# A change to a kernel

A Trainium2 kernel in raw Bass. Each change is traced through the code before it is run; then its result is given, and at the end why.

## The inputs

From the reference program:

~~~python
D_MODEL = 1024
BATCH = 1
SEQ = 512
DEPTH = 1
D_MIX = D_MODEL
D_A = D_MIX // 2
A_GROUPS = 4
A_DH = D_A // A_GROUPS
A_CHUNK = 128
D_B = D_MIX - D_A
B_HEADS = 8
B_DH = D_B // B_HEADS
B_BLOCK = 256
B_TOPK = 3
B_QCHUNK = 64
D_IN_PROJ = 2 * D_A + 3 * D_B
D_PLE = 256
N_GROUPS = 4
EXP_PER_GROUP = 8
N_EXPERTS = N_GROUPS * EXP_PER_GROUP
D_FF_EXP = 256
TOP_K_EXP = 2
MOE_TCHUNK = 2048
EPS = 1e-6
NEG = -1e30
kernel_name = "hymba_gmlp_moba_hiermoe_block"
_drawn_inputs = setup_inputs
def setup_inputs(seed: int = 0) -> dict:
    key = jax.random.key(seed)
    ks = jax.random.split(key, 24)
    f = jnp.float32
    nrm = lambda k, shape, s: jax.random.normal(k, shape, f) * s
    gain = lambda k, shape: 1.0 + 0.05 * jax.random.normal(k, shape, f)
    L = DEPTH
    return {
        "x": jax.random.normal(ks[0], (BATCH, SEQ, D_MODEL), f),
        "p": jax.random.normal(ks[1], (DEPTH, BATCH, SEQ, D_PLE), f),
        "g_mix": gain(ks[2], (L, D_MODEL)),
        "w_in": nrm(ks[3], (L, D_MODEL, D_IN_PROJ), D_MODEL ** -0.5),
        "g_v_a": gain(ks[4], (L, D_A)),
        "w_s": nrm(ks[5], (L, A_GROUPS, A_CHUNK, A_CHUNK), A_CHUNK ** -0.5),
        "b_s": 1.0 + 0.1 * jax.random.normal(ks[6], (L, A_GROUPS, A_CHUNK), f),
        "g_q": gain(ks[7], (L, B_DH)),
        "g_k": gain(ks[8], (L, B_DH)),
        "g_out_a": gain(ks[9], (L, D_A)),
        "g_out_b": gain(ks[10], (L, D_B)),
        "w_out": nrm(ks[11], (L, D_MIX, D_MODEL), D_MIX ** -0.5),
        "g_ffn": gain(ks[12], (L, D_MODEL)),
        "w_group": nrm(ks[13], (L, D_MODEL, N_GROUPS), D_MODEL ** -0.5),
        "w_expert": nrm(ks[14], (L, D_MODEL, N_EXPERTS), D_MODEL ** -0.5),
        "w_gate_e": nrm(ks[15], (L, N_EXPERTS, D_MODEL, D_FF_EXP), D_MODEL ** -0.5),
        "w_up_e": nrm(ks[16], (L, N_EXPERTS, D_MODEL, D_FF_EXP), D_MODEL ** -0.5),
        "w_down_e": nrm(ks[17], (L, N_EXPERTS, D_FF_EXP, D_MODEL), D_FF_EXP ** -0.5),
        "g_ple": gain(ks[18], (L, D_MODEL)),
        "w_ple": nrm(ks[19], (L, D_PLE, D_MODEL), D_PLE ** -0.5),
        "w_ple_gate": nrm(ks[20], (L, D_MODEL, D_MODEL), D_MODEL ** -0.5),
    }
def setup_inputs(seed=0):
    import zlib
    import numpy as np
    out = dict(_drawn_inputs(seed))
    spreads = {}
    factors = {'g_ple': 8.0}
    for name, (base, spread) in spreads.items():
        noise = np.random.default_rng([zlib.crc32(name.encode()), seed]).standard_normal(out[name].shape)
        drawn = base * np.exp(spread * noise) if base else spread * noise
        out[name] = __import__('jax').numpy.asarray(drawn.astype(out[name].dtype))
    for name, factor in factors.items():
        out[name] = (out[name] * factor).astype(out[name].dtype)
    return out
~~~

## The kernel

This version passes the check below. Parts that the changes do not touch are left out, as marked.

~~~python
import concourse.bass as bass
from concourse import mybir
from contextlib import ExitStack
F32 = mybir.dt.float32
BF16 = mybir.dt.bfloat16
I32 = mybir.dt.int32
U32 = mybir.dt.uint32
ALU = mybir.AluOpType
ACT = mybir.ActivationFunctionType
AX = mybir.AxisListType
P = 128
S = 512
D = 1024
NT = S // P
KD = D // P
DA = 512
GA = 4
H, DH = 8, 64
E, FF = 32, 256
NG, EPG = 4, 8
BLK = 64
RING = 6
NPAIR = E // 2
PAIRS = 2 * S
NR = NPAIR + (PAIRS - 1) // BLK + 2
N_SMALL = 13
EPS = 1e-6
NEG = -1e30
BIG = 3e38
MAGIC = float(0x5F3759DF)
def hybrid_layer(nc, x, p, g_mix, w_in, g_v_a, w_s, b_s, g_q, g_k, g_out_a, g_out_b, w_out, g_ffn,
                 w_group, w_expert, w_gate_e, w_up_e, w_down_e, g_ple, w_ple, w_ple_gate, out):
    x_v = x[0].rearrange("(t p) d -> t p d", p=P)
    out_v = out[0].rearrange("(t p) d -> t p d", p=P)
# ... lines 35 to 37 left out
    wple_v = w_ple[0].rearrange("(k p) n -> p k n", p=P)
    wpg_v = w_ple_gate[0].rearrange("(p k) n -> p (k n)", k=KD)
    gate_v = w_gate_e[0].rearrange("e (p k) f -> e p (k f)", k=KD)
    up_v = w_up_e[0].rearrange("e (p k) f -> e p (k f)", k=KD)
    down_v = w_down_e[0].rearrange("e (c p) d -> e p c d", p=P)
    hn_dram = nc.dram_tensor("hn_rows", [S, D], F32, kind="Internal").ap()
    y_dram = nc.dram_tensor("y_rows", [PAIRS, D], F32, kind="Internal").ap()
    y_v = y_dram.rearrange("(k t p) d -> t p k d", k=2, p=P)
    ctx = ExitStack()
    with ctx:
        def sb(name, shape, dt=F32):
            return ctx.enter_context(nc.sbuf_tensor(name, shape, dt))
        def sem(name):
            return ctx.enter_context(nc.semaphore(name))
        h = sb("h", [P, NT, D])
        mem = sb("mem", [P, 3 * 12288 + 8960])
        slots = [mem[:, n * 6144:(n + 1) * 6144].rearrange("p (a b) -> p a b", a=3) for n in range(RING)]
        a1 = mem[:, 12288:24576]
        a2 = mem[:, 24576:36864]
        work = mem[:, 36864:]
        xnT = a1[:, 0:4096].rearrange("p (k t) -> p k t", k=KD)
        qTz = a1[:, 0:4096].rearrange("p (h t) -> p h t", h=H)
# ... lines 60 to 62 left out
        hnT = a1[:, 8192:12288].rearrange("p (k t) -> p k t", k=KD)
        win = a2[:, 0:8192].rearrange("p (b k n) -> p b k n", b=2, k=KD)
        wout = a2[:, 0:8192].rearrange("p (k n) -> p k n", k=KD)
        kT = a2[:, 8192:10240].rearrange("p (j t) -> p j t", j=4)
        v_b = a2[:, 10240:12288].rearrange("p (t n) -> p t n", t=NT)
        wple = a2[:, 8192:10240].rearrange("p (k n) -> p k n", k=2)
        p_sb = a2[:, 10240:11264].rearrange("p (t n) -> p t n", t=NT)
        pT = a2[:, 11264:12288].rearrange("p (k t) -> p k t", k=2)
        chunks = (u_a, v_a, q_b, k_b, v_b)
        yT = work[:, 0:4096].rearrange("p (k t) -> p k t", k=8)
        pW = work[:, 0:4096].rearrange("p (t n) -> p t n", t=NT)
        probs = work[:, 4096:6144].rearrange("p (i k) -> p i k", i=NT)
        PT = work[:, 6144:8704].rearrange("p (b c q) -> p b c q", b=2, c=10)
        xs = work[:, 6144:8192].rearrange("p (b d) -> p b d", b=2)
        junk = work[:, 5120:6144]
        sqs = work[:, 4096:4608]
        wsT = work[:, 4608:5120].rearrange("p (g t) -> p g t", g=GA)
        wsb = work[:, 8192:8704].rearrange("p (g s) -> p g s", g=GA)
        xg = work[:, 4096:5120]
        xgT = work[:, 5120:6144].rearrange("p (k s) -> p k s", k=KD)
        ysb = work[:, 6144:7168]
        sil = work[:, 8192:8448].rearrange("p (b f) -> p b f", b=2)
        act = work[:, 8448:8704].rearrange("p (b f) -> p b f", b=2)
        aT = work[:, 8704:8960].rearrange("p (b f) -> p b f", b=2)
        wpg = a1[:, 0:8192].rearrange("p (k n) -> p k n", k=KD)
        yg = [a2[:, b * 2048:(b + 1) * 2048].rearrange("p (k d) -> p k d", k=2) for b in range(2)]
        hpT = a2[:, 4096:6144].rearrange("p (b k t) -> p b k t", b=2, k=KD)
        sg = a2[:, 6144:7168].rearrange("p (b n) -> p b n", b=2)
        gva = sb("gva", [P, DA])
        ident = sb("ident", [P, P])
# ... lines 93 to 103 left out
        ssn = sb("ssn", [P, 3, 32])
        rsn = sb("rsn", [P, 3, 32])
        ssab = sb("ssab", [P, 2, NT])
        rsab = sb("rsab", [P, 2, NT])
        rt = sb("rt", [P, 32])
        mx = sb("mx", [P, H * NT])
        nmx = sb("nmx", [P, H * NT])
        rsum = sb("rsum", [P, H * NT])
        rrec = sb("rrec", [P, H * NT])
        scratch = a2[:, 0:4096]
        used = [0]
        def tmp(*shape, rows=P, dt=F32):
            n, at = 1, used[0]
            for d in shape:
                n *= d
            used[0] += n
            assert used[0] <= 4096
            v = scratch[0:rows, at:at + n]
            if dt is not F32:
                v = v.bitcast(dt)
            names = "abc"[:len(shape)]
            return v.rearrange(f"p ({' '.join(names)}) -> p {' '.join(names)}", **dict(zip(names, shape)))
        lgT = tmp(S, rows=NG + E)
        lg = tmp(NT, NG + E)
        r4 = tmp(NT, 4)
        oh_g = tmp(NT, NG)
# ... lines 130 to 140 left out
        chunks_of = tmp(E)
        nr = tmp(NPAIR)
        incl = tmp(NPAIR)
        base = tmp(NPAIR)
        z0 = tmp(E)
        Ri = tmp(NT, E, dt=I32)
# ... lines 147 to 152 left out
        ohs = tmp(2 * NT, P)
        ohb = tmp(2 * NT, NR)
        tbl = tmp(NR)
        tb2 = tmp(NR)
        regf = tmp(49)
        Mb = sb("Mb", [P, NT, E], BF16)
        cw = sb("cw", [P, 2, NT])
        gidx = sb("gidx", [P, NR], U32)
        sidx = sb("sidx", [P, NR], U32)
        gcol = sb("gcol", [P, 1], U32)
        scol = sb("scol", [P, 1], U32)
        regs = sb("regs", [P, 49], I32)
        rowv = sb("rowv", [P, 2, NT])
        n64 = sb("n64", [P, EPG])
        odd64 = sb("odd64", [P, NPAIR, 2])
        first = sb("first", [P, EPG])
        slf = sb("slf", [P, P])
        ps = [ctx.enter_context(nc.psum_tensor(f"ps{i}", [P, 512], F32)) for i in range(8)]
# ... lines 171 to 175 left out
        ld_ple = sem("ld_ple")
        ld_gu = [sem(f"ld_gu{b}") for b in range(RING)]
        ld_down = [sem(f"ld_down{b}") for b in range(RING)]
        ld_wpg = sem("ld_wpg")
        ld_xg = sem("ld_xg")
        ld_yg = [sem(f"ld_yg{b}") for b in range(2)]
        st_hn = [sem(f"st_hn{b}") for b in range(2)]
        st_y = sem("st_y")
        st_out = sem("st_out")
# ... lines 185 to 216 left out
        sb_read = sem("sb_read")
        wo_done = sem("wo_done")
        h_ready = sem("h_ready")
        lgt_done = sem("lgt_done")
# ... lines 221 to 230 left out
        pp_ready = sem("pp_ready")
        pw_done = sem("pw_done")
        pw_ready = sem("pw_ready")
        xgt_done = sem("xgt_done")
        xgt_ready = sem("xgt_ready")
        gu_done = sem("gu_done")
        sil_ready = sem("sil_ready")
        act_ready = sem("act_ready")
        at_done = sem("at_done")
        at_ready = sem("at_ready")
        block_done = sem("block_done")
        ysb_ready = sem("ysb_ready")
        h2_ready = sem("h2_ready")
        pg_done = sem("pg_done")
        sg_ready = sem("sg_ready")
        sg_used = sem("sg_used")
        out_ready = sem("out_ready")
        dve_step = sem("dve_step")
        pool_step = sem("pool_step")
        column_ready = sem("column_ready")
        ORDER = [2, 3, 1, 4, 0]
        block = ctx.enter_context(nc.Block())
        @block.sync
        def _(sp):
            def load_expert(slot, gate, up, down):
                sp.dma_start(slots[slot][:, 0], gate).then_inc(ld_gu[slot], 16)
                sp.dma_start(slots[slot][:, 1], up).then_inc(ld_gu[slot], 16)
                sp.dma_start(slots[slot][:, 2].rearrange("p (c d) -> p c d", c=2), down).then_inc(ld_down[slot], 16)
            def load_static(e):
                load_expert(e % RING, gate_v[e], up_v[e], down_v[e])
            def load_at(slot, e):
                load_expert(slot, gate_v[bass.ds(e, 1)].rearrange("a p n -> p (a n)"),
                            up_v[bass.ds(e, 1)].rearrange("a p n -> p (a n)"),
                            down_v[bass.ds(e, 1)].rearrange("a p c d -> p (a c) d"))
            for t in range(NT):
                sp.dma_start(h[:, t], x_v[t]).then_inc(ld_x[t], 16)
            for n in range(2):
                sp.dma_start(win[:, n], win_v[:, :, ORDER[n] * 512:ORDER[n] * 512 + 512]).then_inc(ld_win[n], 16)
            load_static(0)
            load_static(1)
            for n in range(2, 5):
                sp.wait_ge(proj_done, NT * (n - 1))
                sp.dma_start(win[:, n % 2], win_v[:, :, ORDER[n] * 512:ORDER[n] * 512 + 512])\
                    .then_inc(ld_win[n % 2], 16)
            for b, n in ((1, 3), (0, 4)):
                sp.wait_ge(proj_done, NT * (n + 1))
                sp.dma_start(wout[:, 4 * b:4 * b + 4], wout_v[:, 4 * b:4 * b + 4]).then_inc(ld_wout[b], 16)
            sp.wait_ge(pv_done, H)
            sp.dma_start(wple, wple_v).then_inc(ld_ple, 16)
            sp.dma_start(p_sb, p_v).then_inc(ld_ple, 16)
            sp.wait_ge(yat_done, NT)
            load_static(2)
            for t in range(NT):
                sp.wait_ge(xs_ready[1], t + 1)
                sp.dma_start(hn_dram[t * P:t * P + P], xs[:, t % 2]).then_inc(st_hn[t % 2], 16)
            sp.wait_ge(lgt_done, 1)
            load_static(3)
            sp.wait_ge(idx_ready, 1)
            load_static(4)
            sp.wait_ge(pw_done, 2 * NT)
            load_static(5)
            with sp.Fori(0, 4) as i:
                for s in range(3):
                    used_at = sp.value_load(regs[0:1, bass.ds(3 * i + (NPAIR + s), 1)], min_val=2, max_val=2 * NR)
                    sp.wait_ge(block_done, used_at + 2)
                    for w in range(2):
                        sp.wait_ge(ld_gu[(2 * s + w - 1) % RING], 32 * i + (64 if s + w else 32))
                        load_at(2 * s + w, 6 * i + (6 + 2 * s + w))
            for q in (NPAIR - 4, NPAIR - 3):
                used_at = sp.value_load(regs[0:1, NPAIR + q:NPAIR + q + 1], min_val=2, max_val=2 * NR)
                sp.wait_ge(block_done, used_at + 2)
                if q == NPAIR - 4:
                    for w in range(2):
                        sp.wait_ge(ld_gu[(E - 3 + w) % RING], 32 * ((E - 3 + w) // RING + 1))
                        load_static(E - 2 + w)
                else:
                    sp.dma_start(wpg, wpg_v.rearrange("p (k n) -> p k n", k=KD)).then_inc(ld_wpg, 16)
            rounds = sp.value_load(regs[0:1, 48:49], min_val=NPAIR, max_val=NR - 2)
            sp.wait_ge(st_y, 16 * rounds)
            for t in range(NT):
                if t >= 2:
                    sp.wait_ge(h2_ready, 2 * (t - 1))
                sp.dma_start(yg[t % 2], y_v[t]).then_inc(ld_yg[t % 2], 16)
            for t in range(NT):
                sp.wait_ge(out_ready, t + 1)
                sp.dma_start(out_v[t], h[:, t]).then_inc(st_out, 16)
            sp.wait_ge(st_out, 16 * NT)
        @block.gpsimd
        def _(pool):
            steps = [0]
            def link(ins):
                steps[0] += 1
                ins.then_inc(pool_step, 1)
                pool.wait_ge(pool_step, steps[0])
            link(pool.memset(ident[:, :], 0.0))
            link(pool.affine_select(out=ident[:, :], in_=ident[:, :], compare_op=ALU.not_equal, fill=1.0, base=0,
                                    pattern=[[-1, P]], channel_multiplier=1))
            link(pool.memset(causal[:, :], 0.0))
            link(pool.affine_select(out=causal[:, :], in_=causal[:, :], compare_op=ALU.is_ge, fill=NEG, base=0,
                                    pattern=[[-1, P]], channel_multiplier=1))
            link(pool.memset(ones_b[:, :], 1.0))
            link(pool.affine_select(out=earlier[:, :], in_=ones_b[:, :], compare_op=ALU.is_gt, fill=0.0, base=0,
                                    pattern=[[1, P]], channel_multiplier=-1))
            for dst, pattern, first_value, mult in ((rowv, [[S, 2], [P, NT]], 1, 1), (n64, [[BLK, EPG]], 0, 0),
                                                    (odd64, [[0, NPAIR], [BLK, 2]], 0, 0),
                                                    (first, [[-1, EPG]], EPG, 0), (slf, [[1, P]], 0, 0)):
                link(pool.iota(dst[:], pattern=pattern, base=first_value, channel_multiplier=mult,
                               allow_small_or_imprecise_dtypes=True))
            pool.memset(ones1[:, :], 1.0).then_inc(consts, 1)
            pool.wait_ge(ws_ready, 1)
            pool.affine_select(out=wsT, in_=wsT, compare_op=ALU.is_ge, fill=0.0, base=0,
                               pattern=[[0, GA], [1, P]], channel_multiplier=-1).then_inc(ws_ready, 1)
            pool.wait_ge(ws_ready, 2)
            pool.wait_ge(proj_done, 5 * NT)
            pool.memset(qTz[64:128].rearrange("p (j b) t -> p j b t", b=2)[:, :, 0], 0.0).then_inc(qz_zero, 1)
            pool.wait_ge(qz_zero, 1)
            pool.memset(qTz[0:64].rearrange("p (j b) t -> p j b t", b=2)[:, :, 1], 0.0).then_inc(qz_zero, 1)
            pool.wait_ge(idx_ready, 1)
            for b in range(2):
                pool.wait_ge(st_hn[b], 32)
            rounds = pool.value_load(regs[0:1, 48:49], min_val=NPAIR, max_val=NR - 2)
            pool.indirect_dma_start(out=xg, out_offset=None, in_=hn_dram,
                                    in_offset=bass.IndirectOffsetOnAxis(ap=gidx[:, 0:1], axis=0)).then_inc(ld_xg, 16)
            pool.wait_ge(xgt_done, 2)
            pool.indirect_dma_start(out=xg, out_offset=None, in_=hn_dram,
                                    in_offset=bass.IndirectOffsetOnAxis(ap=gidx[:, 1:2], axis=0)).then_inc(ld_xg, 16)
            with pool.Fori(0, rounds) as r:
                pool.wait_ge(xgt_done, 2 * r + 4)
                pool.tensor_copy(gcol[:, :], gidx[:, bass.ds(r + 2, 1)]).then_inc(column_ready, 1)
                pool.wait_ge(column_ready, 1)
                pool.sem_clear(column_ready)
                pool.indirect_dma_start(out=xg, out_offset=None, in_=hn_dram,
                                        in_offset=bass.IndirectOffsetOnAxis(ap=gcol[:, :], axis=0))\
                    .then_inc(ld_xg, 16)
                pool.wait_ge(ysb_ready, 2 * r + 4)
                pool.tensor_copy(scol[:, :], sidx[:, bass.ds(r, 1)]).then_inc(column_ready, 1)
                pool.wait_ge(column_ready, 1)
                pool.sem_clear(column_ready)
                pool.indirect_dma_start(out=y_dram, out_offset=bass.IndirectOffsetOnAxis(ap=scol[:, :], axis=0),
                                        in_=ysb, in_offset=None, bounds_check=PAIRS - 1, oob_is_err=False)\
                    .then_inc(st_y, 16)
        @block.tensor
        def _(pe):
            mm = nc.tensor.matmul
            def transposes_of_tile(k, t, bank=None):
                pe.wait_ge(xs_ready[k], t + 1)
                back = 2 if k == 0 else 1
                if t >= back:
                    pe.wait_ge(nT_ready[k], t - back + 1)
                rows = xs[:, t % 2].rearrange("p (a k) -> p k a", k=KD)
                bank = 2 * (t % 2) if k == 0 else 4
                for j in range(KD):
                    last = nc.tensor.transpose(ps[bank + j // 4][:, j % 4 * P:j % 4 * P + P], rows[:, j], ident[:, :])
                last.then_inc(xt_done[k], 1)
            pe.wait_ge(consts, 1)
            def project(n, t):
                m = n * NT + t
                if n == 0:
                    pe.wait_ge(nT_ready[0], t + 1)
                if t == 0 or n == 0:
                    pe.wait_ge(ld_win[n % 2], 16 * (n // 2 + 1))
                if m >= 2:
                    pe.wait_ge(proj_ev, m - 1)
                for k in range(KD):
                    last = mm(ps[4 + m % 2][:, :], xnT[:, k, t * P:t * P + P], win[:, n % 2, k],
                              start=(k == 0), stop=(k == KD - 1))
                last.then_inc(proj_done, 1)
# ... lines 398 to 430 left out
            def scores(hh, i):
                n = hh * NT + i
                if hh:
                    pe.wait_ge(exp_done, n - NT + 1)
                mm(ps[i][:, 0:(i + 1) * P], qTz[:, hh, i * P:i * P + P], kT[:, hh // 2, 0:(i + 1) * P],
                   start=True, stop=True).then_inc(s_done, 1)
# ... lines 437 to 475 left out
            def squares_of_y_b():
                pe.wait_ge(ysq_ready, 4)
                for t in range(NT):
                    for j in range(4):
                        last = mm(ps[6][:, t:t + 1], ysq[:, j, t * P:t * P + P], ones1[:, :],
                                  start=(j == 0), stop=(j == 3))
                last.then_inc(sb_done, 1)
# ... lines 483 to 485 left out
            def output_rows(t):
                for half in range(2):
                    n = 2 * t + half
                    if n >= 2:
                        pe.wait_ge(h_ready, n - 1)
                    if n == 0:
                        pe.wait_ge(exp_done, H * NT)
                    for w in range(2):
                        for k in range(4):
                            last = mm(ps[2 * (n % 2) + w][:, :], yT[:, 4 * w + k, t * P:t * P + P],
                                      wout[:, 4 * w + k, half * 512:half * 512 + 512], start=(k == 0), stop=(k == 3))
                    last.then_inc(wo_done, 1)
            pe.wait_ge(yb_ready, 4)
            for t in range(NT):
                output_rows(t)
                if t == 0:
                    squares_of_y_b()
                else:
                    transposes_of_tile(1, t - 1)
            pe.wait_ge(ld_ple, 32)
            def embedding(t):
                pe.wait_ge(pp_ready, t + 1)
                for half in range(2):
                    n = 2 * t + half
                    if n >= 2:
                        pe.wait_ge(pw_ready, n - 1)
                    for k in range(2):
                        last = mm(ps[n % 2][:, :], pT[:, k, t * P:t * P + P], wple[:, k, half * 512:half * 512 + 512],
                                  start=(k == 0), stop=(k == 1))
                    last.then_inc(pw_done, 1)
            for t in range(NT):
                if t:
# ... lines 518 to 532 left out
            pe.wait_ge(h_ready, 2 * NT)
            embedding(0)
            pe.wait_ge(mb_ready, 1)
            for t in range(NT):
                for t2 in range(t + 1):
                    mm(ps[5][:, t * E:t * E + E], (earlier if t2 == t else ones_b)[:, :], Mb[:, t2],
                       start=(t2 == 0), stop=(t2 == t))
            for t2 in range(NT):
                last = mm(ps[5][:, NT * E:NT * E + E], ones_b[:, :], Mb[:, t2], start=(t2 == 0), stop=(t2 == NT - 1))
            last.then_inc(rank_done, 1)
            embedding(1)
            pe.wait_ge(oh_ready, 1)
            for n in range(2 * NT):
                last = mm(ps[6][:, 0:NR], ohs[:, n], ohb[:, n],
                          start=(n == 0), stop=(n == 2 * NT - 1))
            last.then_inc(idx_done, 1)
            embedding(2)
            embedding(3)
            pe.wait_ge(idx_ready, 1)
            def transpose_half(half, n):
                rows = xg.rearrange("p (a k) -> p k a", k=KD)
                pe.wait_ge(ld_xg, n)
                for k in range(4):
                    last = nc.tensor.transpose(ps[6 + half][:, k * P:k * P + P], rows[:, 4 * half + k], ident[:, :])
                last.then_inc(xgt_done, 1)
            def expert_round(n, pair, loaded):
                pe.wait_ge(xgt_ready, n + 2)
                for s in range(2):
                    w = slots[2 * pair + s]
                    pe.wait_ge(ld_gu[2 * pair + s], 32 * loaded)
                    pe.wait_ge(act_ready, n + (s + 1))
                    for k in range(KD):
                        for c in range(2):
                            last = mm(ps[s][64 * c:64 * c + 64, 0:256], xgT[:, k, s * BLK:s * BLK + BLK],
                                      w[:, 0:2, k * FF + c * P:k * FF + c * P + P], start=(k == 0), stop=(k == KD - 1))
                    last.then_inc(gu_done, 1)
                for s in range(2):
                    w = slots[2 * pair + s]
                    pe.wait_ge(act_ready, n + (s + 3))
                    nc.tensor.transpose(ps[4][:, s * P:s * P + P], act[:, s], ident[:, :]).then_inc(at_done, 1)
                    transpose_half(s, 8 * n + 32)
                    pe.wait_ge(ld_down[2 * pair + s], 16 * loaded)
                    pe.wait_ge(at_ready, n + (s + 1))
                    pe.wait_ge(ysb_ready, n + (s + 1))
                    for c in range(2):
                        for half in range(2):
                            last = mm(ps[2 + s][64 * half:64 * half + 64, :], aT[:, s, c * 64:c * 64 + 64],
                                      w[:, 2, c * D + half * 512:c * D + half * 512 + 512],
                                      start=(c == 0), stop=(c == 1))
                    last.then_inc(block_done, 1)
            def pair_rounds(q, pair, loaded):
                rounds = pe.value_load(regs[0:1, bass.ds(q, 1)], min_val=1, max_val=S // BLK)
                before = pe.value_load(regs[0:1, bass.ds(q + 2 * NPAIR, 1)], min_val=0, max_val=2 * NR)
                with pe.Fori(0, rounds) as k:
                    expert_round(before + 2 * k, pair, loaded)
            pe.sem_inc(at_done, 2)
            pe.sem_inc(block_done, 2)
            pe.wait_ge(pw_ready, 2 * NT)
            for half in range(2):
                transpose_half(half, 16)
            with pe.Fori(0, NPAIR // 3) as i:
                for s in range(3):
                    pair_rounds(3 * i + s, s, i + 1)
            pair_rounds(NPAIR - 1, 0, NPAIR // 3 + 1)
            pe.wait_ge(ld_wpg, 16)
            for t in range(NT):
                transposes_of_tile(2, t)
                for half in range(2):
                    n = 2 * t + half
                    if half == 0:
                        pe.wait_ge(nT_ready[2], t + 1)
                    if n >= 2:
                        pe.wait_ge(sg_ready, n - 1)
                    for k in range(KD):
                        last = mm(ps[n % 2][:, :], hpT[:, t % 2, k], wpg[:, k, half * 512:half * 512 + 512],
                                  start=(k == 0), stop=(k == KD - 1))
                    last.then_inc(pg_done, 1)
        @block.scalar
        def _(act_e):
            e_ = nc.scalar
            def squares(k, t):
                e_.activation(junk, h[:, t], ACT.Square, accum_out=ss3[:, k, t:t + 1]).then_inc(sq_done[k], 1)
                act_e.wait_ge(sq_done[k], t + 1)
            small = [(wsb, w_s[0].rearrange("g t s -> t g s")),
# ... lines 617 to 627 left out
                     (wr[:, :, NG:], w_expert[0].rearrange("(p k) n -> p k n", k=KD))]
            assert len(small) == N_SMALL
            act_e.dma_start(g3[:, 0], g_mix[0].rearrange("(p k) -> p k", k=KD)).then_inc(ld_gain, 16)
            for t in range(NT):
# ... lines 632 to 635 left out
            for n, c in enumerate(ORDER):
                for t in range(NT):
                    m = n * NT + t
                    act_e.wait_ge(proj_done, m + 1)
                    e_.activation(chunks[c][:, t], ps[4 + m % 2][:, :], ACT.Gelu_apprx_tanh if c < 2 else ACT.Copy)\
                        .then_inc(proj_ev, 1)
            for t in range(NT):
# ... lines 643 to 650 left out
            def exps(hh, i):
                n = hh * NT + i
                act_e.wait_ge(nmx_ready, n + 1)
                e_.activation(probs[:, i, 0:(i + 1) * P], ps[i][:, 0:(i + 1) * P], ACT.Exp, bias=nmx[:, n:n + 1],
                              scale=DH ** -0.5, accum_out=rsum[:, n:n + 1]).then_inc(exp_done, 1)
# ... lines 656 to 682 left out
            act_e.wait_ge(ex_in, 1)
            e_.activation(lg[:, :, 0:NG], lg[:, :, 0:NG], ACT.Exp).then_inc(ex_out, 1)
            act_e.wait_ge(ex_in, 2)
            e_.activation(m12[:, 2], m12[:, 1], ACT.Exp).then_inc(ex_out, 1)
            for n in range(2 * NT):
                act_e.wait_ge(pw_done, n + 1)
                e_.activation(pW[:, n // 2, n % 2 * 512:n % 2 * 512 + 512], ps[n % 2][:, :], ACT.Copy)\
                    .then_inc(pw_ready, 1)
            act_e.wait_ge(idx_ready, 1)
            rounds = act_e.value_load(regs[0:1, 48:49], min_val=NPAIR, max_val=NR - 2)
            act_e.sem_inc(ysb_ready, 2)
            def round_of_blocks(r, first):
                for s in range(2):
                    act_e.wait_ge(gu_done, 2 * r + (s + 1))
                    act_e.wait_ge(act_ready, 2 * r + (s + 1))
                    e_.activation(sil[:, s], ps[s][:, 0:P], ACT.Silu).then_inc(sil_ready, 1)
                for s in range(2):
                    act_e.wait_ge(block_done, 2 * r + (s + 3))
                    if s == 0 and not first:
                        act_e.wait_ge(st_y, 16 * r)
                    for half in range(2):
                        ins = e_.activation(ysb[s * BLK:s * BLK + BLK, half * 512:half * 512 + 512],
                                            ps[2 + s][64 * half:64 * half + 64, :], ACT.Copy)
                    ins.then_inc(ysb_ready, 1)
            round_of_blocks(0, True)
            with act_e.Fori(1, rounds) as r:
                round_of_blocks(r, False)
            def sigmoids(t):
                for half in range(2):
                    n = 2 * t + half
                    act_e.wait_ge(pg_done, n + 1)
                    if n >= 2:
                        act_e.wait_ge(sg_used, n - 1)
                    e_.activation(sg[:, n % 2], ps[n % 2][:, :], ACT.Sigmoid).then_inc(sg_ready, 1)
# ... lines 717 to 723 left out
        def _(dve):
            v = nc.vector
            steps = [0]
            def link(ins):
                steps[0] += 1
                ins.then_inc(dve_step, 1)
                dve.wait_ge(dve_step, steps[0])
            def rsqrt(dst, m, n, width):
                t = rt[:, 0:width]
                link(v.tensor_scalar(m, m, 1.0 / n, EPS, ALU.mult, ALU.add))
                link(v.tensor_scalar(dst.bitcast(I32), m.bitcast(I32), 1, None, ALU.logical_shift_right))
                link(v.tensor_scalar(dst.bitcast(I32), dst.bitcast(I32), -1.0, MAGIC, ALU.mult, ALU.add))
                for _ in range(3):
                    link(v.tensor_tensor(t, dst, dst, ALU.mult))
                    link(v.scalar_tensor_tensor(out=t, in0=t, scalar=-0.5, in1=m, op0=ALU.mult, op1=ALU.mult))
                    link(v.scalar_tensor_tensor(out=dst, in0=t, scalar=1.5, in1=dst, op0=ALU.add, op1=ALU.mult))
            def scaled_rows(k, t):
                dve.wait_ge(sq_done[k], t + 1)
                rsqrt(rs[:, k, t:t + 1], ss3[:, k, t:t + 1], D, 1)
                if t >= 2:
                    dve.wait_ge(xt_done[k], t - 1)
                    if k == 1:
                        dve.wait_ge(st_hn[t % 2], 16)
                v.tensor_scalar(xs[:, t % 2], h[:, t], rs[:, k, t:t + 1], None, ALU.mult).then_inc(xs_ready[k], 1)
            def normed(k, t, dst):
                dve.wait_ge(xt_done[k], t + 1)
                bank = 2 * (t % 2) if k == 0 else 4
                for b in range(2):
                    ins = v.tensor_tensor(dst[:, 4 * b:4 * b + 4],
                                          ps[bank + b][:, :].rearrange("p (k t) -> p k t", k=4),
                                          g3[:, k, 4 * b:4 * b + 4].unsqueeze(2).broadcast_to([P, 4, P]), ALU.mult)
                ins.then_inc(nT_ready[k], 1)
            dve.sem_inc(act_ready, 2)
            dve.wait_ge(ld_gain, 16)
            scaled_rows(0, 0)
# ... lines 759 to 764 left out
            for n, c in enumerate(ORDER[0:3]):
# ... lines 766 to 773 left out
                for t in range(NT):
                    a = chunks[c][:, t].rearrange("p (a b) -> p a b", b=w)
                    ins = v.tensor_tensor(a, a, rsn[:, n, t * m:t * m + m].unsqueeze(2).broadcast_to([P, m, w]), ALU.mult)
                    if n < 2:
                        ins.then_inc(qk_ready, 1)
                    else:
                        link(ins)
                        v.tensor_tensor(v_a[:, t], v_a[:, t], gva[:, :], ALU.mult).then_inc(v_ready, 1)
# ... lines 782 to 796 left out
            def row_max(hh, i):
                n = hh * NT + i
                dve.wait_ge(s_done, n + 1)
                diag = ps[i][:, i * P:i * P + P]
                link(v.tensor_tensor(diag, diag, causal[:, :], ALU.add))
                link(v.tensor_reduce(mx[:, n:n + 1], ps[i][:, 0:(i + 1) * P], axis=AX.X, op=ALU.max))
                v.tensor_scalar(nmx[:, n:n + 1], mx[:, n:n + 1], -DH ** -0.5, None, ALU.mult).then_inc(nmx_ready, 1)
# ... lines 804 to 831 left out
            for t in range(NT):
                for half in range(2):
                    n = 2 * t + half
                    dve.wait_ge(wo_done, n + 1)
                    cols = h[:, t, half * 512:half * 512 + 512]
                    link(v.tensor_tensor(cols, cols, ps[2 * (n % 2)][:, :], ALU.add))
                    v.scalar_tensor_tensor(out=cols, in0=ps[2 * (n % 2) + 1][:, :], scalar=rsab[:, 1, t:t + 1], in1=cols,
                                           op0=ALU.mult, op1=ALU.add).then_inc(h_ready, 1)
                scaled_rows(1, t)
                if t:
                    normed(1, t - 1, hnT[:, :, (t - 1) * P:t * P])
            normed(1, NT - 1, hnT[:, :, (NT - 1) * P:NT * P])
            dve.wait_ge(lg_done, 1)
            link(v.tensor_copy(lg[:, :, :], ps[4][:, 0:NT * (NG + E)].rearrange("p (t n) -> p t n", t=NT)))
            def col(a):
                return a.unsqueeze(2)
            def one_hot_of_max(dst, src, top, n):
                link(v.tensor_reduce(top, src, axis=AX.X, op=ALU.max))
                link(v.tensor_tensor(dst, src, col(top).broadcast_to([P, NT, n]), ALU.is_equal))
                link(v.tensor_tensor(dst, dst, first[:, 0:n].unsqueeze(1).broadcast_to([P, NT, n]), ALU.mult))
                link(v.tensor_reduce(r4[:, :, 3], dst, axis=AX.X, op=ALU.max))
                link(v.tensor_tensor(dst, dst, col(r4[:, :, 3]).broadcast_to([P, NT, n]), ALU.is_equal))
# ... lines 854 to 889 left out
            link(v.scalar_tensor_tensor(out=z0[:, :].rearrange("p (q b) -> p q b", b=2),
                                        in0=base[:, :].unsqueeze(2).broadcast_to([P, NPAIR, 2]), scalar=float(P),
                                        in1=odd64[:, :, :], op0=ALU.mult, op1=ALU.add))
            link(v.tensor_scalar(Fi[:, :, :], Ri[:, :, :], 6, None, ALU.logical_shift_right))
            link(v.tensor_scalar(Ri[:, :, :], Ri[:, :, :], BLK - 1, None, ALU.bitwise_and))
            link(v.scalar_tensor_tensor(out=r32[:, :, :], in0=Fi[:, :, :], scalar=float(P), in1=Ri[:, :, :],
                                        op0=ALU.mult, op1=ALU.add))
# ... lines 897 to 904 left out
            link(v.tensor_copy(rowf[:, :], posi[:, :, :].rearrange("p k t -> p (k t)")))
            link(v.tensor_tensor(ohb[:, :, :], slf[:, 0:NR].unsqueeze(1).broadcast_to([P, 2 * NT, NR]),
                                 rndf[:, :].unsqueeze(2).broadcast_to([P, 2 * NT, NR]), ALU.is_equal))
            link(v.tensor_tensor(ohb[:, :, :], ohb[:, :, :], rowv[:, :, :].rearrange("p k t -> p (k t)").unsqueeze(2)
                                 .broadcast_to([P, 2 * NT, NR]), ALU.mult))
            v.tensor_tensor(ohs[:, :, :], slf[:, :].unsqueeze(1).broadcast_to([P, 2 * NT, P]),
                            rowf[:, :].unsqueeze(2).broadcast_to([P, 2 * NT, P]), ALU.is_equal).then_inc(oh_ready, 1)
            link(v.tensor_copy(regf[:, 0:NPAIR], nr[:, :]))
            link(v.tensor_scalar(regf[:, NPAIR:2 * NPAIR], incl[:, :], 2.0, None, ALU.mult))
            link(v.tensor_scalar(regf[:, 2 * NPAIR:3 * NPAIR], base[:, :], 2.0, None, ALU.mult))
            link(v.tensor_copy(regf[:, 48:49], incl[:, NPAIR - 1:NPAIR]))
            link(v.tensor_copy(regs[:, :], regf[:, :]))
            dve.wait_ge(idx_done, 1)
            link(v.tensor_scalar(tbl[:, :], ps[6][:, 0:NR], -1.0, 0.0, ALU.add, ALU.max))
            link(v.tensor_scalar(tb2[:, :], ps[6][:, 0:NR], float(S), float(-S), ALU.is_gt, ALU.mult))
            link(v.tensor_tensor(gidx[:, :], tbl[:, :], tb2[:, :], ALU.add))
            link(v.tensor_scalar(tb2[:, :], ps[6][:, 0:NR], 0.0, float(4 * PAIRS), ALU.is_equal, ALU.mult))
            v.tensor_tensor(sidx[:, :], tbl[:, :], tb2[:, :], ALU.add).then_inc(idx_ready, 1)
            dve.wait_ge(idx_ready, 1)
            rounds = dve.value_load(regs[0:1, 48:49], min_val=NPAIR, max_val=NR - 2)
            def xgt_copy(m, half):
                dve.wait_ge(xgt_done, m)
                v.tensor_tensor(xgT[:, 4 * half:4 * half + 4], ps[6 + half][:, :].rearrange("p (k s) -> p k s", k=4),
                                g3[:, 1, 4 * half:4 * half + 4].unsqueeze(2).broadcast_to([P, 4, P]), ALU.mult)\
                    .then_inc(xgt_ready, 1)
            for half in range(2):
                xgt_copy(half + 1, half)
            with dve.Fori(0, rounds) as r:
                for s in range(2):
                    dve.wait_ge(sil_ready, 2 * r + (s + 1))
                    dve.wait_ge(at_done, 2 * r + (s + 1))
                    v.tensor_tensor(act[:, s], sil[:, s], ps[s][:, P:2 * P], ALU.mult).then_inc(act_ready, 1)
                for s in range(2):
                    dve.wait_ge(at_done, 2 * r + (s + 3))
                    dve.wait_ge(block_done, 2 * r + (s + 1))
                    v.tensor_copy(aT[:, s], ps[4][:, s * P:s * P + P]).then_inc(at_ready, 1)
                    xgt_copy(2 * r + (s + 3), s)
            def combine(t):
                dve.wait_ge(ld_yg[t % 2], 16 * (t // 2 + 1))
                for k in range(2):
                    v.scalar_tensor_tensor(out=h[:, t], in0=yg[t % 2][:, k], scalar=cw[:, k, t:t + 1], in1=h[:, t],
                                           op0=ALU.mult, op1=ALU.add).then_inc(h2_ready, 1)
                    dve.wait_ge(h2_ready, 2 * t + k + 1)
            def finish(t):
                for half in range(2):
                    n = 2 * t + half
                    dve.wait_ge(sg_ready, n + 1)
                    c = slice(half * 512, half * 512 + 512)
                    v.tensor_tensor(pW[:, t, c], pW[:, t, c], sg[:, n % 2], ALU.mult).then_inc(sg_used, 1)
                    dve.wait_ge(sg_used, n + 1)
                    last = v.tensor_tensor(h[:, t, c], h[:, t, c], pW[:, t, c], ALU.add)
                    if half == 0:
                        link(last)
                last.then_inc(out_ready, 1)
# ... lines 959 to 965 left out
_INS = ["x", "p", "g_mix", "w_in", "g_v_a", "w_s", "b_s", "g_q", "g_k", "g_out_a", "g_out_b", "w_out", "g_ffn",
        "w_group", "w_expert", "w_gate_e", "w_up_e", "w_down_e", "g_ple", "w_ple", "w_ple_gate"]
def kernel(**inputs):
    import numpy as np
    import concourse.bacc as bacc
    from concourse.bass_utils import run_bass_kernel_spmd
    nc = bacc.Bacc("TRN2", target_bir_lowering=False, num_devices=1)
    arrays, args = {}, []
    for name in _INS:
        a = np.ascontiguousarray(inputs[name])
        arrays[f"in_{name}"] = a
        args.append(nc.dram_tensor(f"in_{name}", a.shape, mybir.dt.from_np(a.dtype), kind="ExternalInput").ap())
    out = nc.dram_tensor("out_h", (1, S, D), F32, kind="ExternalOutput").ap()
# ... lines 979 to 982 left out
~~~

## The check

Each version is built for the chip and then run in the instruction-level simulator with its race detector on. The run must end, and the outputs must be finite and agree with the reference within bounds. A version can fail by a data race, a semaphore race, a deadlock, NaN or inf, wrong values, a read of memory that it has not written, or a refusal by the build. The simulator fills memory that was never written with NaN and refuses most reads of bytes that still belong to an earlier tile.

## Change 1, to the kernel above

~~~diff
--- before.py
+++ after.py
@@ -22,7 +22,7 @@
 RING = 6
 NPAIR = E // 2
 PAIRS = 2 * S
-NR = NPAIR + (PAIRS - 1) // BLK + 2
+NR = NPAIR + (PAIRS - 1) // BLK + 1
 N_SMALL = 13
 EPS = 1e-6
 NEG = -1e30
@@ -110,14 +110,14 @@
         nmx = sb("nmx", [P, H * NT])
         rsum = sb("rsum", [P, H * NT])
         rrec = sb("rrec", [P, H * NT])
-        scratch = a2[:, 0:4096]
+        scratch = work[:, 5120:8960]
         used = [0]
         def tmp(*shape, rows=P, dt=F32):
             n, at = 1, used[0]
             for d in shape:
                 n *= d
             used[0] += n
-            assert used[0] <= 4096
+            assert used[0] <= 3840
             v = scratch[0:rows, at:at + n]
             if dt is not F32:
                 v = v.bitcast(dt)
@@ -252,16 +252,32 @@
         block = ctx.enter_context(nc.Block())
         @block.sync
         def _(sp):
-            def load_expert(slot, gate, up, down):
+            def load_gate(slot, gate):
                 sp.dma_start(slots[slot][:, 0], gate).then_inc(ld_gu[slot], 16)
+            def load_up(slot, up):
                 sp.dma_start(slots[slot][:, 1], up).then_inc(ld_gu[slot], 16)
+            def load_down(slot, down):
                 sp.dma_start(slots[slot][:, 2].rearrange("p (c d) -> p c d", c=2), down).then_inc(ld_down[slot], 16)
             def load_static(e):
-                load_expert(e % RING, gate_v[e], up_v[e], down_v[e])
-            def load_at(slot, e):
-                load_expert(slot, gate_v[bass.ds(e, 1)].rearrange("a p n -> p (a n)"),
-                            up_v[bass.ds(e, 1)].rearrange("a p n -> p (a n)"),
-                            down_v[bass.ds(e, 1)].rearrange("a p c d -> p (a c) d"))
+                load_gate(e % RING, gate_v[e])
+                load_up(e % RING, up_v[e])
+                load_down(e % RING, down_v[e])
+            def refill(pair, q, e, turn):
+                ends = sp.value_load(regs[0:1, bass.ds(q + NPAIR, 1)], min_val=2, max_val=2 * NR)
+                before = (2 * pair - 1) % RING
+                turn_before = turn if pair == 0 else turn + 1
+                for s in range(2):
+                    sp.wait_ge(gu_done, ends + (s + 1))
+                    if s == 0:
+                        sp.wait_ge(ld_gu[before], 32 * turn_before)
+                    else:
+                        sp.wait_ge(ld_down[before], 16 * turn_before)
+                    load_gate(2 * pair + s, gate_v[bass.ds(e + s, 1)].rearrange("a p n -> p (a n)"))
+                    load_up(2 * pair + s, up_v[bass.ds(e + s, 1)].rearrange("a p n -> p (a n)"))
+                sp.wait_ge(ld_gu[2 * pair], 32 * turn + 32)
+                for s in range(2):
+                    sp.wait_ge(block_done, ends + (s + 1))
+                    load_down(2 * pair + s, down_v[bass.ds(e + s, 1)].rearrange("a p c d -> p (a c) d"))
             for t in range(NT):
                 sp.dma_start(h[:, t], x_v[t]).then_inc(ld_x[t], 16)
             for n in range(2):
@@ -280,32 +296,32 @@
             sp.dma_start(p_sb, p_v).then_inc(ld_ple, 16)
             sp.wait_ge(yat_done, NT)
             load_static(2)
+            load_gate(3, gate_v[3])
             for t in range(NT):
                 sp.wait_ge(xs_ready[1], t + 1)
                 sp.dma_start(hn_dram[t * P:t * P + P], xs[:, t % 2]).then_inc(st_hn[t % 2], 16)
+            sp.wait_ge(wo_done, 2 * NT)
+            load_static(4)
+            load_gate(5, gate_v[5])
             sp.wait_ge(lgt_done, 1)
-            load_static(3)
+            load_up(3, up_v[3])
+            load_down(3, down_v[3])
+            sp.wait_ge(pw_done, 2 * NT)
+            sp.wait_ge(ld_xg, 16)
+            load_up(5, up_v[5])
+            load_down(5, down_v[5])
             sp.wait_ge(idx_ready, 1)
-            load_static(4)
-            sp.wait_ge(pw_done, 2 * NT)
-            load_static(5)
             with sp.Fori(0, 4) as i:
-                for s in range(3):
-                    used_at = sp.value_load(regs[0:1, bass.ds(3 * i + (NPAIR + s), 1)], min_val=2, max_val=2 * NR)
-                    sp.wait_ge(block_done, used_at + 2)
-                    for w in range(2):
-                        sp.wait_ge(ld_gu[(2 * s + w - 1) % RING], 32 * i + (64 if s + w else 32))
-                        load_at(2 * s + w, 6 * i + (6 + 2 * s + w))
-            for q in (NPAIR - 4, NPAIR - 3):
-                used_at = sp.value_load(regs[0:1, NPAIR + q:NPAIR + q + 1], min_val=2, max_val=2 * NR)
-                sp.wait_ge(block_done, used_at + 2)
-                if q == NPAIR - 4:
-                    for w in range(2):
-                        sp.wait_ge(ld_gu[(E - 3 + w) % RING], 32 * ((E - 3 + w) // RING + 1))
-                        load_static(E - 2 + w)
-                else:
-                    sp.dma_start(wpg, wpg_v.rearrange("p (k n) -> p k n", k=KD)).then_inc(ld_wpg, 16)
-            rounds = sp.value_load(regs[0:1, 48:49], min_val=NPAIR, max_val=NR - 2)
+                for pair in range(3):
+                    refill(pair, 3 * i + pair, 6 * i + (6 + 2 * pair), i + 1)
+            refill(0, NPAIR - 4, E - 2, NPAIR // 3)
+            ends = sp.value_load(regs[0:1, 2 * NPAIR - 3:2 * NPAIR - 2], min_val=2, max_val=2 * NR)
+            sp.wait_ge(block_done, ends + 2)
+            wpg_kn = wpg_v.rearrange("p (k n) -> p k n", k=KD)
+            for half in range(2):
+                c = slice(half * 512, half * 512 + 512)
+                sp.dma_start(wpg[:, :, c], wpg_kn[:, :, c]).then_inc(ld_wpg, 16)
+            rounds = sp.value_load(regs[0:1, 48:49], min_val=NPAIR, max_val=NR - 1)
             sp.wait_ge(st_y, 16 * rounds)
             for t in range(NT):
                 if t >= 2:
@@ -348,20 +364,21 @@
             pool.wait_ge(idx_ready, 1)
             for b in range(2):
                 pool.wait_ge(st_hn[b], 32)
-            rounds = pool.value_load(regs[0:1, 48:49], min_val=NPAIR, max_val=NR - 2)
+            rounds = pool.value_load(regs[0:1, 48:49], min_val=NPAIR, max_val=NR - 1)
             pool.indirect_dma_start(out=xg, out_offset=None, in_=hn_dram,
                                     in_offset=bass.IndirectOffsetOnAxis(ap=gidx[:, 0:1], axis=0)).then_inc(ld_xg, 16)
             pool.wait_ge(xgt_done, 2)
             pool.indirect_dma_start(out=xg, out_offset=None, in_=hn_dram,
                                     in_offset=bass.IndirectOffsetOnAxis(ap=gidx[:, 1:2], axis=0)).then_inc(ld_xg, 16)
-            with pool.Fori(0, rounds) as r:
-                pool.wait_ge(xgt_done, 2 * r + 4)
-                pool.tensor_copy(gcol[:, :], gidx[:, bass.ds(r + 2, 1)]).then_inc(column_ready, 1)
+            def gather(r):
+                pool.wait_ge(xgt_done, 2 * r)
+                pool.tensor_copy(gcol[:, :], gidx[:, bass.ds(r, 1)]).then_inc(column_ready, 1)
                 pool.wait_ge(column_ready, 1)
                 pool.sem_clear(column_ready)
                 pool.indirect_dma_start(out=xg, out_offset=None, in_=hn_dram,
                                         in_offset=bass.IndirectOffsetOnAxis(ap=gcol[:, :], axis=0))\
                     .then_inc(ld_xg, 16)
+            def scatter(r):
                 pool.wait_ge(ysb_ready, 2 * r + 4)
                 pool.tensor_copy(scol[:, :], sidx[:, bass.ds(r, 1)]).then_inc(column_ready, 1)
                 pool.wait_ge(column_ready, 1)
@@ -369,6 +386,10 @@
                 pool.indirect_dma_start(out=y_dram, out_offset=bass.IndirectOffsetOnAxis(ap=scol[:, :], axis=0),
                                         in_=ysb, in_offset=None, bounds_check=PAIRS - 1, oob_is_err=False)\
                     .then_inc(st_y, 16)
+            with pool.Fori(0, rounds - 1) as r:
+                gather(r + 2)
+                scatter(r)
+            scatter(rounds - 1)
         @block.tensor
         def _(pe):
             mm = nc.tensor.matmul
@@ -541,12 +562,12 @@
                 last = mm(ps[5][:, NT * E:NT * E + E], ones_b[:, :], Mb[:, t2], start=(t2 == 0), stop=(t2 == NT - 1))
             last.then_inc(rank_done, 1)
             embedding(1)
+            embedding(2)
             pe.wait_ge(oh_ready, 1)
             for n in range(2 * NT):
                 last = mm(ps[6][:, 0:NR], ohs[:, n], ohb[:, n],
                           start=(n == 0), stop=(n == 2 * NT - 1))
             last.then_inc(idx_done, 1)
-            embedding(2)
             embedding(3)
             pe.wait_ge(idx_ready, 1)
             def transpose_half(half, n):
@@ -585,6 +606,7 @@
                 before = pe.value_load(regs[0:1, bass.ds(q + 2 * NPAIR, 1)], min_val=0, max_val=2 * NR)
                 with pe.Fori(0, rounds) as k:
                     expert_round(before + 2 * k, pair, loaded)
+            pe.sem_inc(gu_done, 2)
             pe.sem_inc(at_done, 2)
             pe.sem_inc(block_done, 2)
             pe.wait_ge(pw_ready, 2 * NT)
@@ -594,7 +616,7 @@
                 for s in range(3):
                     pair_rounds(3 * i + s, s, i + 1)
             pair_rounds(NPAIR - 1, 0, NPAIR // 3 + 1)
-            pe.wait_ge(ld_wpg, 16)
+            pe.wait_ge(ld_wpg, 32)
             for t in range(NT):
                 transposes_of_tile(2, t)
                 for half in range(2):
@@ -689,11 +711,11 @@
                 e_.activation(pW[:, n // 2, n % 2 * 512:n % 2 * 512 + 512], ps[n % 2][:, :], ACT.Copy)\
                     .then_inc(pw_ready, 1)
             act_e.wait_ge(idx_ready, 1)
-            rounds = act_e.value_load(regs[0:1, 48:49], min_val=NPAIR, max_val=NR - 2)
+            rounds = act_e.value_load(regs[0:1, 48:49], min_val=NPAIR, max_val=NR - 1)
             act_e.sem_inc(ysb_ready, 2)
             def round_of_blocks(r, first):
                 for s in range(2):
-                    act_e.wait_ge(gu_done, 2 * r + (s + 1))
+                    act_e.wait_ge(gu_done, 2 * r + (s + 3))
                     act_e.wait_ge(act_ready, 2 * r + (s + 1))
                     e_.activation(sil[:, s], ps[s][:, 0:P], ACT.Silu).then_inc(sil_ready, 1)
                 for s in range(2):
@@ -921,7 +943,7 @@
             link(v.tensor_scalar(tb2[:, :], ps[6][:, 0:NR], 0.0, float(4 * PAIRS), ALU.is_equal, ALU.mult))
             v.tensor_tensor(sidx[:, :], tbl[:, :], tb2[:, :], ALU.add).then_inc(idx_ready, 1)
             dve.wait_ge(idx_ready, 1)
-            rounds = dve.value_load(regs[0:1, 48:49], min_val=NPAIR, max_val=NR - 2)
+            rounds = dve.value_load(regs[0:1, 48:49], min_val=NPAIR, max_val=NR - 1)
             def xgt_copy(m, half):
                 dve.wait_ge(xgt_done, m)
                 v.tensor_tensor(xgT[:, 4 * half:4 * half + 4], ps[6 + half][:, :].rearrange("p (k s) -> p k s", k=4),
~~~

### Trace

**Step 1. The hunks in order.**
1. `NR` becomes 16 + 1023 // 64 + 1 = 32 (was 33). It sizes `ohb`, `tbl`, `tb2`, `gidx`, `sidx`.
2. `scratch` moves from `a2[:, 0:4096]` to `work[:, 5120:8960]`, limit 3840.
3. SP's expert load is split into gate, up and down. `refill` waits on `gu_done`, `ld_gu`, `ld_down`, `block_done`.
4. SP prologue: the loads of slots 3 and 5 are split into pieces; slot 4 and the gates of slots 3 and 5 move earlier. The refill loop is rewritten, and `wpg` is loaded in two halves.
5. Pool: `gather`/`scatter` functions; loop of `rounds - 1` trips plus a last scatter.
6. PE: `embedding(2)` moves before the index matmuls.
7. PE: `pe.sem_inc(gu_done, 2)`; `ld_wpg` wait becomes 32.
8. ACT: `gu_done` wait gains 2. Bounds become `NR - 1` on four engines.

**Step 2. NR.** The old bound `NR - 2` was 31 and the new `NR - 1` is 31. Gathers use columns 0, 1 and r + 2 for r up to rounds - 2, so at most column `rounds` = 31, inside 32. Scatter uses at most column 30. `slf[:, 0:NR]` and `ps[6][:, 0:NR]` stay inside their tensors.

**Step 3. Where scratch now lies.** `work` is 8960 wide, so 5120:8960 is 3840 floats and in bounds. It overlays `junk` (5120:6144), `xs` (6144:8192), `xgT`, `ysb`, `sil`, `act`, `aT`. In scratch offsets, `xs` slot 0 is 1024:2048 and slot 1 is 2048:3072. The old home overlaid only `win`/`wout` and the later `yg`, so who still reads `xs` is a new question.

**Step 4. `junk`.** ACT's last square for k = 1 is tile 3, and `scaled_rows(1, 3)` waits `sq_done[1]` >= 4. The logits need `hnT`, which follows that on DVE. `lgT` at 5120:5632 therefore comes after `junk`, whichever left-out line writes it.

**Step 5. `xs` readers: PE.** `normed(1, 3)` waits `xt_done[1]` >= 4, so the PE transposes have finished before DVE's router work.

**Step 6. `xs` readers: the SP stores.** SP runs `sp.dma_start(hn_dram[t * P:t * P + P], xs[:, t % 2]).then_inc(st_hn[t % 2], 16)` for t = 0..3.
- t = 0: reads slot 0, `st_hn[0]` to 16. t = 1: slot 1, `st_hn[1]` to 16.
- DVE's `dve.wait_ge(st_hn[t % 2], 16)` at t = 2 and t = 3 covers those two.
- t = 2: reads slot 0, `st_hn[0]` to 32. t = 3: slot 1, `st_hn[1]` to 32. The printed wait for 32 is Pool's `pool.wait_ge(st_hn[b], 32)`, after `pool.wait_ge(idx_ready, 1)`.

Which scratch tile falls on these slots? Printed tiles before `ohs`: 512 + 144 + 16 + 16 + 32 + 16 + 16 + 16 + 32 + 128 = 928, plus the left-out ones. `ohs` is 8 * 128 = 1024. After it come 256 + 32 + 32 + 49 = 369. With the assert holding, `ohs` starts no later than 3840 - 1393 = 2447 and no earlier than 928. At either end its 1024 floats meet 1024:3072: at 928 it covers 928:1952, at 2447 it covers 2447:3471. The overlap is certain wherever the left-out tiles put it.

**Step 7. Does anything order stores 2 and 3 before the write of `ohs`?** The write is `v.tensor_tensor(ohs[:, :, :], ...).then_inc(oh_ready, 1)` on DVE. Ahead of it DVE waits on `lg_done`, the ACT exps and the rank counts.
- PE's `rank_done` follows `h_ready`, `embedding(0)` and `mb_ready`. None is raised by the stores.
- ACT's `ex_out` and `pw_ready` follow DVE and PE.
- SP after the stores waits `wo_done`, `lgt_done`, `pw_done`, `ld_xg`; it waits on no `st_hn`, and the loads it issues then are consumed only by expert rounds after `idx_ready`.
- Pool's wait for 32 comes after `idx_ready`, which DVE raises after `ohs` has been written and read.

`xs_ready[1]` shows only that the store may start. The Trainium skill says of DMA that the completion semaphore is the order an author has, and that waits happen on the issuing sequencer. So the reads by stores 2 and 3 have no order against DVE's overwrite. In the old layout `ohs` lay in `a2`; the later overwriter of `xs` was `ysb`, which stands behind a gather and so behind Pool's wait. Left-out DVE lines could hold another `st_hn` wait, but the change adds none and the old layout had no use for one.

**Step 8. Scratch against later tenants.** `xgT`, `ysb`, `sil` and `act` are first written after `idx_ready`, which follows `idx_done` (PE's reads of `ohs`, `ohb`) and the linked reads of `tbl`, `regf`. The needed results live in `regs`, `gidx`, `sidx`, `cw`, outside `work`. This side holds.

**Step 9. Early loads.** Slot 4 is `a2[0:6144]` and slot 5's gate `a2[6144:8192]`; both lie in `wout`, and `sp.wait_ge(wo_done, 2 * NT)` ends its reads. Slot 5's up and down cover `wple`, `p_sb`, `pT`, closed by `pw_done` >= 8. Slot 3's gate is `a1[6144:8192]`, sent after `yat_done`; the tenants there are in left-out lines 60 to 62, so it stays unjudged.

**Step 10. Refill counts.** Let `ends` = 2R. With the initial 2, the last round's blocks bring `gu_done` to 2R + 1 and 2R + 2, exactly `ends + (s + 1)`; `block_done` likewise. First trip, i = 0, pair 0: `before` = 5, turn 1, `ld_gu[5]` >= 32, the static load. Pair 1: `before` = 1, turn 2, `ld_gu[1]` >= 64, its refill. Middle trip, i = 2, pair 2: `before` = 3, 32 * 4. Last, `refill(0, 12, 30, 5)`: slot 5 has 1 + 4 loads, 160. All are reachable. `wpg` covers slot 2 and slot 3's gate, whose last user is pair 13, entry 29 = `2 * NPAIR - 3`. Two halves give 32.

**Step 11. Pool and PE.** Gathers total 2 + (rounds - 1) = rounds + 1. PE's last `transpose_half(s, 8 * n + 32)` with n = 2(rounds - 1) asks 16 * rounds + 16, which is met. Scatters total `rounds`, matching SP's `16 * rounds`. `gather(r + 2)` still waits 2r + 4.

`embedding(2)` before the index matmuls needs `pp_ready` 3. The printed DVE lines from `idx_done` to the expert loop raise no `pp_ready`, so that engine offers no cycle; the raising line is left out. `sp.wait_ge(ld_xg, 16)` depends on Pool, which needs `idx_ready`, raised by DVE, and the stores, which are earlier on SP.

**Step 12. Weighing.** Counts and bounds hold. The fault that stands is the overlap of `ohs` with `xs` while the stores of tiles 2 and 3 have no wait toward DVE. Timing may leave the values right, but the order is missing on every schedule, so the race detector should report a DRAM store's SBUF read against a DVE write. The remaining doubt is a wait in left-out DVE lines.

Verdict before the run: it fails with a data race (chance of passing: 14 in 100).

### Result

The version failed with a data race.

~~~text
RaceCondition: Single-core race (core 0)
WRITE(mem) without proper synchronization with prior op READ(mem) that updates st_hn0 to 32, but this WRITE only waited on st_hn0 >= 16. The prior op is SDMA packets on HWDGE queue of SP (qSPDynamicHW) engines 0,1,2,3,4,5,6,7,8,9,10,11,12,13,14,15 (#25 on engine 0).
Prior Instruction I-87 :  SP DMACopy wait:S[xs_ready1]>=3 out=[dt.float32@hn_rows_set+262144:[[1024, 128], [1, 1024]]] in=[dt.float32@mem_set+43008:[[45824, 128], [1, 1024]]] queue=qSPDynamicHW mode=Copy oob_is_err=True cce_op=AluOpType.bypass single_packet=False ant_dge_precooked=True  update:S[st_hn0]+=16
Current Instruction I-3113 : DVE TensorReduce wait:S[dve_step]>=299 out=[dt.float32@mem_set+43056:[[45824, 128], [1, 4]]] in=[dt.float32@mem_set+42928:[[45824, 128], [8, 4], [1, 8]]] op=AluOpType.max axis=AxisListType.X  update:S[dve_step]++1
~~~

## Trying a fix

Steps 6 and 7 found it: I-87 is store 2, reading `xs` slot 0 at 43008. I-3113 writes 43056, scratch offset 1072, before `ohs`, so the `st_hn` waits belong at the `lg_done` wait. Store 3 with `st_hn[1]` has the same slip; both need 32.

~~~diff
--- before.py
+++ after.py
@@ -865,4 +865,6 @@
             normed(1, NT - 1, hnT[:, :, (NT - 1) * P:NT * P])
             dve.wait_ge(lg_done, 1)
+            for b in range(2):
+                dve.wait_ge(st_hn[b], 32)
             link(v.tensor_copy(lg[:, :, :], ps[4][:, 0:NT * (NG + E)].rearrange("p (t n) -> p t n", t=NT)))
             def col(a):
~~~

Each `st_hn` semaphore receives two increments of 16, so 32 covers every store before the router tiles are written. The stores wait on `xs_ready[1]` up to 4, raised earlier on DVE, and SP's waits ahead of them (`proj_done`, `pv_done`, `yat_done`) are met by PE before the `wo_done` that DVE had already waited for, so no cycle arises. No space is added. A second fault may still show: the early gate load of slot 3 and `pp_ready` for `embedding(2)` rest on left-out lines, which lowers the chance somewhat. Chance of passing: 86 in 100.

The patched version passed the check.

The pass confirms that full store completion before DVE writes its router tiles closes the race, and that no second fault stops the check; the patched version was not run on a chip. It cures the fault and keeps the new layout. It gives up the overlap of the copy into `lg`, at scratch 512:656 and clear of `xs`, with the stores; a wait just before the first write past offset 1024 would also do.

## Why change 1 failed

The deciding rule comes from the Trainium skill's DMA page: once the full completion count of a DMA has arrived, all its data has landed, so its source reads are over too. The count of 16 that DVE had waited for on `st_hn[0]` is that of store 0 and says nothing of store 2. Before the change the router tiles lay in `a2`, and `ysb`, which reuses slot 0, came behind Pool's wait for 32. On a chip. There too DVE had waited for no full count that covers store 2, so a late read could put router values into `hn_rows`. How often that would happen is not run.

The trace in hindsight. Steps 6 and 7 decided it. The trace's pair was `ohs`; the reported writer is an earlier `TensorReduce`, whose tile is in left-out lines. The cause is the same.

Step 3 is false: "The old home overlaid only `win`/`wout` and the later `yg`". Expert slot 4, `a2[0:6144]`, lies there too, as step 9 itself shows.

Step 7 is false: "the later overwriter of `xs` was `ysb`". `ysb` is `work[:, 6144:7168]`, slot 0 alone.

The message settles the doubt about left-out DVE waits for `st_hn0`: the highest before the reported write was 16. Steps 4, 9 and 11 rested partly on left-out lines; the pass of the patched version shows no fault there under the check.

To carry over. When scratch space moves onto a buffer that DMA stores still read, check that the write of the scratch is ordered after the last store's full completion count on each slot it overlays, by the writing engine's own wait or through another engine's, not merely after the count needed to reuse the slot earlier.
